# A change to a kernel

A Trainium2 kernel in Tile. Each change is traced through the code before it is run; then its result is given, and at the end why.

## The reference

~~~python
import jax, jax.numpy as jnp
from jax import lax
import numpy as np
D_MODEL = 2048
BATCH = 1
SEQ = 512
DEPTH = 1
CHUNK = 64
D_CONV = 1024
CONV_WIDTH = 31
N_HEADS = 16
HEAD_DIM = 64
D_ATTN = N_HEADS * HEAD_DIM
IDX_HEADS = 16
IDX_DIM = 64
TOPK_MAX = 256
Q_BLOCK = 128
N_BRANCH = 2
D_FF = -(-8 * D_MODEL // (3 * 256)) * 256
EPS = 1e-6
SZ_GLU = 2 * D_CONV
SZ_IQ = IDX_HEADS * IDX_DIM
SZ_GATE = N_BRANCH * D_MODEL
OFF_1 = SZ_GLU
OFF_2 = OFF_1 + D_ATTN
OFF_3 = OFF_2 + D_ATTN
OFF_4 = OFF_3 + D_ATTN
OFF_5 = OFF_4 + SZ_IQ
OFF_6 = OFF_5 + IDX_DIM
OFF_7 = OFF_6 + IDX_HEADS
D_IN = OFF_7 + SZ_GATE
kernel_name = "hybrid_conformer_dsa_block"
def rms_norm(x, g):
    xf = x.astype(jnp.float32)
    y = xf * lax.rsqrt(jnp.mean(xf * xf, axis=-1, keepdims=True) + EPS)
    return (y * g.astype(jnp.float32)).astype(x.dtype)
def layer_norm(x, g, b):
    xf = x.astype(jnp.float32)
    mu = jnp.mean(xf, axis=-1, keepdims=True)
    var = jnp.mean(jnp.square(xf - mu), axis=-1, keepdims=True)
    y = (xf - mu) * lax.rsqrt(var + EPS)
    return (y * g.astype(jnp.float32) + b.astype(jnp.float32)).astype(x.dtype)
def conv_branch(u_glu, w_dw, b_dw, g_ln, b_ln, w_out):
    a, gt = jnp.split(u_glu, 2, axis=-1)
    u = a * jax.nn.sigmoid(gt)
    u = lax.conv_general_dilated(
        u, w_dw[:, None, :], window_strides=(1,),
        padding=[(CONV_WIDTH - 1, 0)],
        dimension_numbers=("NWC", "WIO", "NWC"),
        feature_group_count=D_CONV) + b_dw
    u = jax.nn.silu(layer_norm(u, g_ln, b_ln))
    return u @ w_out
def sparse_attn_branch(q, k, v, q_idx, k_idx, w_idx, w_out):
    B, S = q.shape[0], q.shape[1]
    topk = min(TOPK_MAX, S // 4)
    nblk = S // Q_BLOCK
    qb_all = q.reshape(B, nblk, Q_BLOCK, N_HEADS, HEAD_DIM).transpose(1, 0, 2, 3, 4)
    qi_all = q_idx.reshape(B, nblk, Q_BLOCK, IDX_HEADS, IDX_DIM).transpose(1, 0, 2, 3, 4)
    wi_all = w_idx.reshape(B, nblk, Q_BLOCK, IDX_HEADS).transpose(1, 0, 2, 3)
    k4 = k.reshape(B, S, N_HEADS, HEAD_DIM)
    v4 = v.reshape(B, S, N_HEADS, HEAD_DIM)
    k_idx_f = k_idx.astype(jnp.float32)
    key_chunk = jnp.arange(S) // CHUNK
    idx_scale = (IDX_DIM ** -0.5) * (IDX_HEADS ** -0.5)
    attn_scale = HEAD_DIM ** -0.5
    gather = jax.vmap(lambda t, i: t[i])
    def block(args):
        blk, qb, qib, wb = args
        pos = blk * Q_BLOCK + jnp.arange(Q_BLOCK)
        q_chunk = pos // CHUNK
        admissible = key_chunk[None, :] <= q_chunk[:, None]
        rel = jax.nn.relu(jnp.einsum("bqhd,bsd->bqhs", qib.astype(jnp.float32), k_idx_f))
        score = jnp.einsum("bqhs,bqh->bqs", rel, wb.astype(jnp.float32)) * idx_scale
        score = jnp.where(admissible[None], score, -jnp.inf)
        _, sel = lax.top_k(score, topk)
        valid = key_chunk[sel] <= q_chunk[None, :, None]
        k_sel = gather(k4, sel)
        v_sel = gather(v4, sel)
        logits = jnp.einsum("bqhd,bqkhd->bqhk", qb, k_sel).astype(jnp.float32) * attn_scale
        logits = jnp.where(valid[:, :, None, :], logits, -jnp.inf)
        p = jax.nn.softmax(logits, axis=-1).astype(v4.dtype)
        return jnp.einsum("bqhk,bqkhd->bqhd", p, v_sel)
    out = lax.map(block, (jnp.arange(nblk), qb_all, qi_all, wi_all))
    out = out.transpose(1, 0, 2, 3, 4).reshape(B, S, D_ATTN)
    return out @ w_out
def setup_inputs(seed: int = 0) -> dict:
    key = jax.random.key(seed)
    ks = jax.random.split(key, 20)
    f32 = jnp.float32
    def nrm(k, shape, fan_in, gain=1.0):
        return jax.random.normal(k, shape, f32) * (gain * fan_in ** -0.5)
    def ones_noise(k, shape):
        return 1.0 + 0.05 * jax.random.normal(k, shape, f32)
    L = DEPTH
    return {
        "x": jax.random.normal(ks[0], (BATCH, SEQ, D_MODEL), f32),
        "c": jax.random.normal(ks[1], (BATCH, D_MODEL), f32),
        "w_ada": nrm(ks[2], (L, D_MODEL, 6 * D_MODEL), D_MODEL, 0.5),
        "b_ada": 0.02 * jax.random.normal(ks[3], (L, 6 * D_MODEL), f32),
        "g_pre_mix": ones_noise(ks[4], (L, D_MODEL)),
        "w_in": nrm(ks[5], (L, D_MODEL, D_IN), D_MODEL),
        "w_dw": nrm(ks[6], (L, CONV_WIDTH, D_CONV), CONV_WIDTH),
        "b_dw": 0.02 * jax.random.normal(ks[7], (L, D_CONV), f32),
        "g_conv_ln": ones_noise(ks[8], (L, D_CONV)),
        "b_conv_ln": 0.02 * jax.random.normal(ks[9], (L, D_CONV), f32),
        "w_conv_out": nrm(ks[10], (L, D_CONV, D_MODEL), D_CONV),
        "w_attn_out": nrm(ks[11], (L, D_ATTN, D_MODEL), D_ATTN),
        "w_o": nrm(ks[12], (L, D_MODEL, D_MODEL), D_MODEL),
        "g_post_mix": ones_noise(ks[13], (L, D_MODEL)),
        "g_pre_ffn": ones_noise(ks[14], (L, D_MODEL)),
        "w_gate": nrm(ks[15], (L, D_MODEL, D_FF), D_MODEL),
        "w_up": nrm(ks[16], (L, D_MODEL, D_FF), D_MODEL),
        "w_down": nrm(ks[17], (L, D_FF, D_MODEL), D_FF),
        "g_post_ffn": ones_noise(ks[18], (L, D_MODEL)),
    }
def reference(x, c, w_ada, b_ada, g_pre_mix, w_in, w_dw, b_dw, g_conv_ln, b_conv_ln,
              w_conv_out, w_attn_out, w_o, g_post_mix, g_pre_ffn, w_gate, w_up, w_down,
              g_post_ffn):
    c_act = jax.nn.silu(c)
    for l in range(DEPTH):
        mod = c_act @ w_ada[l] + b_ada[l]
        sh1, sc1, gt1, sh2, sc2, gt2 = jnp.split(mod[:, None, :], 6, axis=-1)
        h = rms_norm(x, g_pre_mix[l]) * (1.0 + sc1) + sh1
        proj = h @ w_in[l]
        u_glu, q, k, v, qi, ki, wi, gates = jnp.split(
            proj, [OFF_1, OFF_2, OFF_3, OFF_4, OFF_5, OFF_6, OFF_7], axis=-1)
        y_conv = conv_branch(u_glu, w_dw[l], b_dw[l], g_conv_ln[l], b_conv_ln[l], w_conv_out[l])
        y_attn = sparse_attn_branch(q, k, v, qi, ki, wi, w_attn_out[l])
        g = jax.nn.sigmoid(gates.astype(jnp.float32)).astype(x.dtype)
        g_conv, g_attn = jnp.split(g, 2, axis=-1)
        mixed = (g_conv * y_conv + g_attn * y_attn) @ w_o[l]
        x = x + gt1 * rms_norm(mixed, g_post_mix[l])
        h = rms_norm(x, g_pre_ffn[l]) * (1.0 + sc2) + sh2
        f = (jax.nn.silu(h @ w_gate[l]) * (h @ w_up[l])) @ w_down[l]
        x = x + gt2 * rms_norm(f, g_post_ffn[l])
    return x
_drawn_inputs = setup_inputs
def setup_inputs(seed=0):
    import zlib
    import numpy as np
    out = dict(_drawn_inputs(seed))
    spreads = {}
    factors = {'b_dw': 5.749,
     'g_conv_ln': 3.823,
     'b_conv_ln': 8.0,
     'g_post_mix': 3.674,
     'g_pre_ffn': 2.867,
     'g_post_ffn': 4.09}
    for name, (base, spread) in spreads.items():
        noise = np.random.default_rng([zlib.crc32(name.encode()), seed]).standard_normal(out[name].shape)
        drawn = base * np.exp(spread * noise) if base else spread * noise
        out[name] = __import__('jax').numpy.asarray(drawn.astype(out[name].dtype))
    for name, factor in factors.items():
        out[name] = (out[name] * factor).astype(out[name].dtype)
    return out
~~~

## The kernel

This version passes the check below. Parts that the changes do not touch are left out, as marked.

~~~python
from contextlib import ExitStack
import concourse.bass as bass
import concourse.tile as tile
from concourse import mybir
from concourse.masks import make_identity
from concourse._compat import with_exitstack
F32 = mybir.dt.float32
F32R = mybir.dt.float32r
BF16 = mybir.dt.bfloat16
AF = mybir.ActivationFunctionType
ALU = mybir.AluOpType
P = 128
D = 2048
S = 512
KT = D // P
NB = S // P
DC = 1024
DA = 1024
HEADS = 16
HD = 64
CW = 31
TOPK = 128
FF = 5632
EPS = 1e-6
OFF_Q = 2048
OFF_K = 3072
OFF_V = 4096
OFF_QI = 5120
OFF_GA = 6224
OFF_GB = 8272
NEG = -3.0e38
USED = -3.4e38
AHEAD = 4000
BEHIND = 1200
SPLIT = 2
GATE_AT = 0
BRIDGE = 3
LAG = (4, 6)
SIDE_G = (5, 10)
SIDE_Y = (0, 3, 5, 8, 10, 13)
SIDE_O = (1, 4, 7, 10)
SIDE_BEHIND = 1000
@with_exitstack
def block_kernel(ctx: ExitStack, tc, x, c, w_ada, b_ada, g_pre_mix, w_in, w_dw, b_dw,
                 g_conv_ln, b_conv_ln, w_conv_out, w_attn_out, w_o, g_post_mix,
                 g_pre_ffn, w_gate, w_up, w_down, g_post_ffn, out):
    nc = tc.nc
    x, out = x[0], out[0]
    w_ada, w_in, w_conv_out, w_attn_out, w_o, w_gate, w_up, w_down = (
        w[0] for w in (w_ada, w_in, w_conv_out, w_attn_out, w_o, w_gate, w_up, w_down))
    def rows(w):
        return w.rearrange("(t p) n -> p t n", p=P)
    ada_r, win_r, wc_r, wa_r, wo_r, wg_r, wu_r, wd_r = (
        rows(w) for w in (w_ada, w_in, w_conv_out, w_attn_out, w_o, w_gate, w_up, w_down))
    const = ctx.enter_context(tc.tile_pool(name="const", bufs=1))
    big = ctx.enter_context(tc.tile_pool(name="big", bufs=1))
    front = ctx.enter_context(ExitStack())
    mid = ctx.enter_context(ExitStack())
    wp = mid.enter_context(tc.tile_pool(name="wp", bufs=3))
    wk = front.enter_context(tc.tile_pool(name="wk", bufs=1, side="right"))
    uk = front.enter_context(tc.tile_pool(name="uk", bufs=1, side="right"))
    ps = ctx.enter_context(tc.tile_pool(name="ps", bufs=1, space=bass.MemoryType.PSUM))
    dram = ctx.enter_context(tc.tile_pool(name="dram", bufs=1, space=bass.MemoryType.DRAM))
    def big_a(name, dt):
        return big.tile([P, 8192], dt, tag="A", bufs=2, name=name)
    def two_halves(name, dt):
        return [big.tile([P, 4096], dt, tag=t, name=name) for t in ("Ta", "Tb")]
    def three_parts(name, dt):
        return [big.tile([P, n], dt, tag=t, name=name)
                for t, n in (("Za", 4096), ("Zb", 2560), ("Zc", 1536))]
    def pair(name):
        return ps.tile([P, 2, 512], F32, tag="M", bufs=2, name=name)
    def single(name):
        return ps.tile([P, 512], F32, tag="S", bufs=4, name=name)
    def work(name, dt=F32, n=512):
        return wk.tile([P, n], dt, tag="work", bufs=6, name=name)
    def chan(name):
        return uk.tile([P, S + CW - 1], F32, tag="u", bufs=11, name=name)
    def tiny(name, n):
        return wk.tile([P, n], F32, tag="tiny", bufs=8, name=name)
    def load(parts):
        raw = wp.tile([P, 1024], F32, tag="raw", name="raw")
        used = 0
        for src, n in parts:
            dst = raw[:, used:used + n]
            if len(src.shape) == 3:
                dst = dst.rearrange("p (a b) -> p a b", a=src.shape[1])
            elif len(src.shape) == 4:
                dst = dst.rearrange("p (a b c) -> p a b c", a=src.shape[1], b=src.shape[2])
            nc.sync.dma_start(dst, src)
            used += n
        return raw, used
    def halves(hi, lo, src):
        nc.scalar.activation(hi, src, AF.Copy)
        nc.vector.tensor_sub(lo, src, hi.bitcast(F32))
    def weights(parts):
        with tc.high_priority(offset=AHEAD):
            raw, n = load(parts)
            hi = wp.tile([P, 1024], F32R, tag="hi", name="whi")
            lo = wp.tile([P, 1024], F32R, tag="lo", name="wlo")
            halves(hi[:, :n], lo[:, :n], raw[:, :n])
        return hi, lo
    def mm3(o, sh, sl, mh, ml, start, stop):
        nc.tensor.matmul(o, sh, mh, start=start, stop=False)
        nc.tensor.matmul(o, sh, ml, start=False, stop=False)
        nc.tensor.matmul(o, sl, mh, start=False, stop=stop)
    slot, due = [0], {}
    def at(n, f):
        due.setdefault(n, []).append(f)
    def tick():
        for f in due.pop(slot[0], ()):
            f()
        slot[0] += 1
    ident = const.tile([P, P], F32, name="ident")
    make_identity(nc, ident)
    ones = const.tile([P, P], F32, name="ones")
    nc.vector.memset(ones, 1.0)
    mhalf = const.tile([P, 4], F32, name="mhalf")
    nc.vector.memset(mhalf, -0.5)
    def rstd(dst, ss, n, cols):
        nc.vector.tensor_scalar(dst, ss, 1.0 / n, EPS, op0=ALU.mult, op1=ALU.add)
        nc.gpsimd.tensor_tensor(dst, dst, mhalf[:, :cols], ALU.pow)
    row_a, row_b = work("row_a"), work("row_b")
    taps = w_dw[0].rearrange("t (j p) -> (t j) p", p=P)
    nc.sync.dma_start(row_a[96:112, :P], c[0].rearrange("(r p) -> r p", p=P))
    for dst, src in ((row_a[0:96, :P], b_ada[0]), (row_a[112:128, :P], g_pre_mix[0]),
                     (row_b[0:16, :P], g_pre_ffn[0]), (row_b[16:24, :P], g_conv_ln[0]),
                     (row_b[24:32, :P], b_conv_ln[0]), (row_b[32:40, :P], b_dw[0])):
        nc.scalar.dma_start(dst, src.rearrange("(r p) -> r p", p=P))
    nc.scalar.dma_start(row_b[0:124, 128:256], taps[0:124])
    nc.scalar.dma_start(row_b[0:124, 256:384], taps[124:248])
    col_a = const.tile([P, P], F32, name="col_a")
    col_b = const.tile([P, 40], F32, name="col_b")
    wdw = const.tile([P, 248], F32, name="wdw")
    tp = single("tp_small")
    nc.tensor.transpose(tp[:, 0:128], row_a[:, :P], ident)
    nc.tensor.transpose(tp[:, 128:168], row_b[0:40, :P], ident[:40, :40])
    nc.tensor.transpose(tp[:, 168:292], row_b[0:124, 128:256], ident[:124, :124])
    nc.tensor.transpose(tp[:, 292:416], row_b[0:124, 256:384], ident[:124, :124])
    nc.vector.tensor_copy(col_a, tp[:, 0:128])
    nc.vector.tensor_copy(col_b, tp[:, 128:168])
    nc.vector.tensor_copy(wdw, tp[:, 168:416])
    g1c = col_a[:, 112:128]
    g2c = col_b[:, 0:16]
    gcc, bcc, bdc = col_b[:, 16:24], col_b[:, 24:32], col_b[:, 32:40]
    cs = const.tile([P, KT], F32, name="cs")
    nc.scalar.activation(cs, col_a[:, 96:112], AF.Silu)
    nc.vector.tensor_scalar_add(col_a[:, 16:32], col_a[:, 16:32], 1.0)
    nc.vector.tensor_scalar_add(col_a[:, 64:80], col_a[:, 64:80], 1.0)
    scale1 = const.tile([P, KT], F32, name="scale1")
    shift1 = const.tile([P, KT], F32, name="shift1")
    scale2, shift2 = scale1, shift1
    def col_sum(acc, n, pieces, vec, raw_tile):
        t = 0
        for parts in pieces:
            raw = raw_tile()
            used = 0
            for src in parts:
                m = src.shape[1] * src.shape[2]
                nc.sync.dma_start(raw[:, used:used + m].rearrange("p (a b) -> p a b", a=src.shape[1]), src)
                used += m
            for i in range(used // n):
                w = raw[:, i * n:(i + 1) * n]
                a = acc[:, i * n:(i + 1) * n]
                if t == i:
                    nc.vector.tensor_scalar_mul(a, w, vec[:, t:t + 1])
                else:
                    nc.vector.scalar_tensor_tensor(a, w, vec[:, t:t + 1], a, ALU.mult, ALU.add)
                t += 1
    def ada_side(which, c0, place=None):
        acc = place("acc")[:, :512] if place else uk.tile([P, 512], F32, tag="acc", bufs=2, name="acc")
        o = which * D + c0
        col_sum(acc, 512, [[ada_r[:, t:t + 1, o:o + 512]] for t in range(KT)], cs,
                lambda: chan("ada_raw"))
        return acc
    def ada_cols(acc, n, dst):
        for j in range(n // P):
            for o in range(0, 512, n):
                nc.tensor.matmul(dst[:, j:j + 1], acc[:, o + j * P:o + (j + 1) * P], ones[:, 0:1],
                                 start=o == 0, stop=o + n == 512)
    xnT = [v.rearrange("p (k s) -> p k s", s=S)[:, k] for v in three_parts("xnT", F32)
           for k in range(v.shape[1] // S)]
    xh = [v.rearrange("p (b d) -> p b d", b=2) for v in two_halves("xw", F32)]
    xw = [v[:, b] for v in xh for b in range(2)]
    x_rows = x.rearrange("(b p) d -> p b d", p=P)
    def first_load(k0, n):
        cs_ = slice(k0 * P, k0 * P + n)
        for i in range(2):
            nc.sync.dma_start(xh[i][:, :, cs_], x_rows[:, 2 * i:2 * i + 2, cs_])
    def first_turn(k0, n):
        for k in range(k0, k0 + n // P):
            tpx = single("tpx")
            for b in range(NB):
                nc.tensor.transpose(tpx[:, b * P:(b + 1) * P], xw[b][:, k * P:(k + 1) * P], ident)
            nc.scalar.activation(xnT[k], tpx, AF.Copy)
    def first_norm():
        r4 = tiny("r4", 4)
        for b in range(NB):
            nc.scalar.activation(xw[b], xw[b], AF.Square, accum_out=r4[:, b:b + 1])
        rstd(r4, r4, D, NB)
        return r4
    def norm_row(r4):
        rp = single("rp")
        for b in range(NB):
            nc.tensor.transpose(rp[:, b * P:(b + 1) * P], r4[:, b:b + 1].to_broadcast([P, P]), ident)
        rt = idx[:, 3584:4096]
        nc.scalar.activation(rt, rp, AF.Copy)
        return rt
    h_hi = big_a("h_hi", F32R).rearrange("p (k s) -> p k s", k=KT)
    h_lo = big_a("h_lo", F32R).rearrange("p (k s) -> p k s", k=KT)
    st = [pair("st0"), pair("st1")]
    st = [st[0][:, 0], st[0][:, 1], st[1][:, 0], st[1][:, 1], single("st2"), single("st3"),
          single("st4")]
    def first_sums(k0, n):
        acc = work("ada_acc")
        o = D + k0 * P
        per = 512 // n
        col_sum(acc, n, [[ada_r[:, t:t + per, o:o + n]] for t in range(0, KT, per)], cs,
                lambda: chan("ada_raw"))
        return acc
    def first_inputs(acc, k0, n):
        ac, m = single("ac"), n // P
        ada_cols(acc, n, ac)
        nc.vector.tensor_add(scale1[:, k0:k0 + m], ac[:, 0:m], col_a[:, 16 + k0:16 + m + k0])
        nc.vector.tensor_mul(scale1[:, k0:k0 + m], scale1[:, k0:k0 + m], g1c[:, k0:k0 + m])
        for k in range(k0, k0 + m):
            nc.scalar.activation(xnT[k], xnT[k], AF.Copy, scale=scale1[:, k:k + 1])
            halves(h_hi[:, k], h_lo[:, k], xnT[k])
    def first_weights(k0, n):
        got = []
        for k in range(k0, k0 + n // P):
            raw, m = load([(win_r[:, k, OFF_QI + 256:OFF_GA], OFF_GA - OFF_QI - 256)])
            whi = wp.tile([P, 1024], F32R, tag="hi", name="whi")
            wlo = wp.tile([P, 1024], F32R, tag="lo", name="wlo")
            halves(whi[:, :m], wlo[:, :m], raw[:, :m])
            got.append((k, m, whi, wlo))
        return got
    def first_products(got):
        for k, n, whi, wlo in got:
            for j, o in enumerate(st):
                m = min(P, n - j * P)
                mm3(o[:m], whi[:, j * P:j * P + m], wlo[:, j * P:j * P + m],
                    h_hi[:, k], h_lo[:, k], k == 0, k == KT - 1)
    def shift_sums(c0):
        acc = work("ada_acc")
        col_sum(acc, 512, [[ada_r[:, t:t + 1, c0:c0 + 512]] for t in range(KT)], cs,
                lambda: chan("ada_raw"))
        yield
        ac = single("ac")
        ada_cols(acc, 512, ac)
        k0 = c0 // P
        nc.vector.tensor_add(shift1[:, k0:k0 + 4], ac[:, 0:4], col_a[:, k0:k0 + 4])
        yield
    shifts = [shift_sums(c0) for c0 in range(0, D, 512)]
    got = None
    for k0 in range(0, KT, 2):
        cut = (k0, 256)
        first_load(*cut)
        acc = first_sums(*cut)
        first_turn(*cut)
        first_inputs(acc, *cut)
        new = first_weights(*cut) if k0 == 14 else None
        if new:
            next(shifts[0])
        if got:
            first_products(got)
        got = new or first_weights(*cut)
    r4 = first_norm()
    first_products(got)
    for n, g in enumerate(shifts):
        if n:
            next(g)
        next(g)
    idx = big.tile([P, 4096], F32, tag="Ta", name="idx")
    qiT = idx[:, 0:3072].rearrange("p (t s) -> p t s", t=8)
    wiT = idx[:, 3072:3584]
    idx_s = big.tile([P, 4096], F32R, tag="Tb", name="idx_s")
    ki_hi, ki_lo = idx_s[:, 0:512], idx_s[:, 512:1024]
    for j in range(6):
        nc.scalar.activation(qiT[:, 2 + j], st[j][:, P:], AF.Copy)
    nc.scalar.activation(wiT[0:80], st[6][0:80], AF.Copy)
    def proj_pair(parts_of, klen, sh, sl, name):
        pm = pair(name)
        for k0 in range(0, klen, 4):
            whi, wlo = weights(parts_of(k0))
            for kk in range(4):
                k = k0 + kk
                for j in range(2):
                    lo_col = parts_of.col(kk, j)
                    mm3(pm[:, j], whi[:, lo_col:lo_col + P], wlo[:, lo_col:lo_col + P],
                        sh[:, k], sl[:, k], k == 0, k == klen - 1)
                tick()
        return pm
    class Adjacent:
        def __init__(self, w, c0):
            self.w, self.c0 = w, c0
        def __call__(self, k0):
            return [(self.w[:, k0:k0 + 4, self.c0:self.c0 + 256], 1024)]
        def col(self, kk, j):
            return kk * 256 + j * P
    class Apart:
        def __init__(self, *srcs):
            self.srcs = srcs
        def __call__(self, k0):
            return [(w[:, k0:k0 + 4, c0:c0 + P], 512) for w, c0 in self.srcs]
        def col(self, kk, j):
            return j * 512 + kk * P
    pm = proj_pair(Adjacent(win_r, OFF_QI), KT, h_hi, h_lo, "qi01")
    for j in range(2):
        nc.scalar.activation(qiT[:, j], pm[:, j, P:], AF.Copy)
    rt = norm_row(r4)
    early = []
    for i in range(2):
        pm = proj_pair(Apart((win_r, i * P), (win_r, DC + i * P)), KT, h_hi, h_lo, "glu")
        pre = [chan("u"), chan("gate")[:, :S]]
        nc.vector.memset(pre[0][:, :CW - 1], 0.0)
        nc.scalar.activation(pre[0][:, CW - 1:], pm[:, 0], AF.Copy)
        nc.scalar.activation(pre[1], pm[:, 1], AF.Copy)
        early.append(pre)
    for k in range(KT):
        nc.vector.tensor_mul(xnT[k], xnT[k], rt)
        nc.scalar.activation(xnT[k], xnT[k], AF.Identity, bias=shift1[:, k:k + 1])
        halves(h_hi[:, k], h_lo[:, k], xnT[k])
    ssf = const.tile([P, NB, 4], F32, name="ssf")
    corr = ssf.rearrange("p a b -> p (a b)")
    def corr_unit(q, cols):
# ... lines 327 to 330 left out
        yield
        ac = single("ac")
        for j in range(0, n, P):
            m = min(P, n - j)
            nc.tensor.matmul(ac[:m, j // P:j // P + 1], acc[:, j:j + m], ones[:, 0:1],
                             start=True, stop=True)
        m = min(P, n)
# ... lines 338 to 341 left out
    wi = const.tile([P, NB, 16], F32, name="wi")
    def correct_index():
# ... lines 344 to 348 left out
        halves(ki_hi, ki_lo, wiT)
        wps = single("wps")
        for b in range(NB):
            nc.tensor.transpose(wps[:, b * 16:(b + 1) * 16], wi_s[0:16, b * P:(b + 1) * P],
                                ident[:16, :16])
        nc.scalar.activation(wi.rearrange("p b h -> p (b h)"), wps[:, :64], AF.Copy,
                             scale=(HD ** -0.5) * (HEADS ** -0.5))
    qi_z = big.tile([P, 4096], F32R, tag="Za", name="qi_z")
    qk_s = big.tile([P, 2560], F32R, tag="Zb", name="qk_s")
# ... lines 358 to 360 left out
    keep = big.tile([P, 1536], F32, tag="Zc", name="keep")
# ... lines 362 to 366 left out
    nc.vector.memset(bias[0][0:64, 64:128], NEG)
    def stacked(dst, src, r0):
        here, there = slice(r0, r0 + 64), slice(64 - r0, 128 - r0)
        nc.scalar.activation(dst[here], src[here], AF.Copy)
        nc.vector.tensor_sub(dst[there], src[here], dst[here].bitcast(F32))
    qi_s = [idx_s[:, 1024 + i * 384:1408 + i * 384] for i in range(8)]
    qi_s += [qi_z[:, i * 384:(i + 1) * 384] for i in range(8)]
    def split_index(t):
        q = qiT[:, t]
        nc.vector.tensor_mul(q, q, rt[:, P:])
        nc.scalar.activation(q, q, AF.Identity, bias=corr[:, t:t + 1])
        for i in range(2):
            stacked(qi_s[2 * t + i], q, 64 * i)
    def score_head(b, h):
        n = (b + 1) * P
        r0 = (h % 2) * 64
        sp = single("score")
        cols = slice((b - 1) * P, b * P)
        nc.tensor.matmul(sp[:, :n], qi_s[h][:, cols], ki_hi[:, :n], start=True, stop=False)
        nc.tensor.matmul(sp[:, :n], qi_s[h][r0:r0 + 64, cols], ki_lo[r0:r0 + 64, :n],
                         start=False, stop=True)
        rel = work("rel")
# ... lines 389 to 394 left out
    def pick_start(b):
        nc.vector.memset(bias[b][0:64, b * P + 64:(b + 1) * P], NEG)
    def pick_round(b):
        m8 = tiny("m8", 8)
        nc.vector.max(m8, bias[b])
        nc.vector.match_replace(bias[b], m8, bias[b], USED)
    def pick_end(b):
        nc.vector.tensor_scalar(bias[b], bias[b], USED, NEG, op0=ALU.not_equal, op1=ALU.mult)
# ... lines 403 to 411 left out
    def conv(i):
        with tc.high_priority(offset=-BEHIND):
            conv_now(i)
    def conv_now(i):
        acc = chan("conv")
        u = u_t[i]
        nc.vector.tensor_scalar(acc[:, :S], u[:, 0:S], wdw[:, i:i + 1], bdc[:, i:i + 1],
                                op0=ALU.mult, op1=ALU.add)
        for t in range(1, CW):
            nc.vector.scalar_tensor_tensor(acc[:, :S], u[:, t:t + S],
                                           wdw[:, t * 8 + i:t * 8 + i + 1], acc[:, :S],
                                           ALU.mult, ALU.add)
        conv_t[i] = acc[:, :S]
    done = [0]
    def some_scores(part, parts):
        upto = len(scoring) * part // parts
        for f, *a in scoring[done[0]:upto]:
            f(*a)
        done[0] = upto
    def some_picks(part, parts):
        n = len(picks)
        for f, *a in picks[n * (part - 1) // parts:n * part // parts]:
            f(*a)
# ... lines 435 to 455 left out
    def late_gate(e):
        u, gate = early[e]
        val = u[:, CW - 1:]
        nc.vector.tensor_mul(val, val, rt)
        nc.vector.tensor_mul(gate, gate, rt)
        nc.scalar.activation(gate, gate, AF.Sigmoid, bias=corr[:, 14 + e:15 + e])
        nc.vector.scalar_tensor_tensor(val, val, corr[:, 12 + e:13 + e], gate, ALU.add, ALU.mult)
        u_t[e] = u
    def project_qk(j):
        pm = proj_pair(Apart((win_r, OFF_Q + j * P), (win_r, OFF_K + j * P)), KT, h_hi, h_lo, "qkp")
        for i in range(2):
            rows_ = slice(64 * i, 64 * i + 64)
            stacked(q_s[i], pm[:, 0], 64 * i)
            for r0 in (0, 64):
                nc.scalar.activation(k_hi[i][r0:r0 + 64], pm[rows_, 1], AF.Copy)
            nc.vector.tensor_sub(k_lo[rows_], pm[rows_, 1], k_hi[i][rows_].bitcast(F32))
# ... lines 472 to 474 left out
    vv = big.tile([P, NB, 1024], F32, tag="Za", name="vv")
    for g in range(2):
        pv = pair("v_p")
        banks = [pv[:, 0], pv[:, 1], single("v_s"), single("v_s")]
        for k0 in range(0, KT, 2):
            whi, wlo = weights([(win_r[:, k0:k0 + 2, OFF_V + g * 512:OFF_V + (g + 1) * 512], 1024)])
# ... lines 481 to 483 left out
                    mm3(banks[b], h_hi[:, k, b * P:(b + 1) * P], h_lo[:, k, b * P:(b + 1) * P],
                        whi[:, kk * 512:(kk + 1) * 512], wlo[:, kk * 512:(kk + 1) * 512],
                        k == 0, k == KT - 1)
        for b in range(NB):
            nc.scalar.activation(vv[:, b, g * 512:(g + 1) * 512], banks[b], AF.Copy)
        if g == GATE_AT:
            next(corrs[3])
            late_gate(0)
            late_gate(1)
        some_picks(1 + g, 2)
        conv(6 + g)
    att_d = dram.tile([P, 8, S], F32, name="att_d")
    def attend(base, j):
        for u in range(8):
            b, i = u // 2, u % 2
            st_ = {}
            def first(b=b, i=i, st_=st_):
                n, r0 = (b + 1) * P, i * 64
                lg = single("lg")
                cols = slice(b * P, (b + 1) * P)
                nc.tensor.matmul(lg[:, :n], q_s[i][:, cols], k_hi[i][:, :n], start=True, stop=False)
                nc.tensor.matmul(lg[:, :n], q_s[i][r0:r0 + 64, cols], k_lo[r0:r0 + 64, :n],
                                 start=False, stop=True)
                pr = work("pr")
                sm = tiny("sm", 4)
                nm, rs, rr = sm[:, 0:1], sm[:, 1:2], sm[:, 2:3]
                nc.vector.tensor_tensor_reduce(pr[:, :n], lg[:, :n], bias[b], -(HD ** -0.5),
                                               3.4e38, ALU.add, ALU.min, nm)
                nc.scalar.activation(pr[:, :n], pr[:, :n], AF.Exp, bias=nm, scale=-1.0,
                                     accum_out=rs)
                nc.vector.reciprocal(rr, rs)
                nc.scalar.activation(pr[:, :n], pr[:, :n], AF.Copy, scale=rr)
                st_.update(pr=pr)
            def second(b=b, st_=st_):
                n = (b + 1) * P
                pt = single("pt")
                for kb in range(b + 1):
                    ks = slice(kb * P, (kb + 1) * P)
                    nc.tensor.transpose(pt[:, ks], st_["pr"][:, ks], ident)
                pT = work("pT")
                nc.scalar.activation(pT[:, :n], pt[:, :n], AF.Copy)
                st_["pT"] = pT
            def third(b=b, i=i, st_=st_):
                h = 2 * j + i
                if i == 0:
                    outs[j, b] = single("po")
                po = outs[j, b][:, :P]
                for kb in range(b + 1):
                    nc.tensor.matmul(po[i * HD:(i + 1) * HD], vv[:, kb, h * HD:(h + 1) * HD],
                                     st_["pT"][:, kb * P:(kb + 1) * P], start=kb == 0, stop=kb == b)
                if i == 1:
                    o = work("o")
                    nc.scalar.activation(o[:, :P], outs.pop((j, b))[:, :P], AF.Copy)
                    nc.sync.dma_start(att_d[:, j, b * P:(b + 1) * P], o[:, :P])
            s0 = base + 2 * u
            at(s0, first)
            at(s0 + LAG[0], second)
            at(s0 + LAG[1], third)
    outs = {}
    def layer_norm():
        tot = work("tot")
        nc.vector.tensor_add(tot, conv_t[0], conv_t[1])
        for i in range(2, 8):
            nc.vector.tensor_add(tot, tot, conv_t[i])
        mp = single("mp")
        nc.tensor.matmul(mp, ones, tot, start=True, stop=True)
        mean = work("mean")
        nc.scalar.activation(mean, mp, AF.Copy, scale=1.0 / DC)
        sqs = work("sqs")
        for i in range(8):
            nc.vector.tensor_sub(conv_t[i], conv_t[i], mean)
            sq = work("sq") if i else sqs
            nc.scalar.activation(sq, conv_t[i], AF.Square)
            if i:
                nc.vector.tensor_add(sqs, sqs, sq)
        yield
        vp = single("vp")
        for b in range(NB):
            nc.tensor.matmul(vp[:, b:b + 1], sqs[:, b * P:(b + 1) * P], ones[:, 0:1],
                             start=True, stop=True)
        nc.vector.tensor_copy(lnv, vp[:, :NB])
        rstd(lnv, lnv, DC, NB)
        yield
        rp = single("rp")
        for b in range(NB):
            nc.tensor.transpose(rp[:, b * P:(b + 1) * P], lnv[:, b:b + 1].to_broadcast([P, P]), ident)
        rb = work("rb")
        nc.scalar.activation(rb, rp, AF.Copy)
        for i in range(8):
            nc.vector.tensor_mul(conv_t[i], conv_t[i], rb)
            nc.scalar.activation(conv_t[i], conv_t[i], AF.Silu, bias=bcc[:, i:i + 1],
                                 scale=gcc[:, i:i + 1])
        yield
    lnv = const.tile([P, NB], F32, name="lnv")
    base = slot[0]
    for j in range(8):
        attend(base + 16 * j, j)
    for j in range(1, 8):
        project_qk(j)
        if j < 3:
            conv(j - 1)
        if j == 6:
            norm = layer_norm()
            for n in (0, 10):
                at(slot[0] + n, lambda: next(norm))
    def quarter(j, t):
        return (2, 1, 0, 3)[2 * j + t]
    def weight_sums(f):
        a21, a11, a22, a12, s1, s2, s3, s4 = f
        nc.vector.tensor_add(s1, a21, a22)
        nc.vector.tensor_sub(s2, s1, a11)
        nc.vector.tensor_sub(s3, a11, a21)
        nc.vector.tensor_sub(s4, a12, s2)
    def two(v):
        return v.rearrange("p (a s) -> p a s", a=2)
    def winograd(steps, inputs, ya, yb, spare):
        b11, b21, b22, t1, t2, t3, t4 = inputs
        m, sa, sb = pair("wg"), single("wg_a"), single("wg_b")
        half = (slice(0, 256), slice(256, 512))
        prods = ((2, b21, m[:, 0, half[0]], True, False), (4, t2, m[:, 0, half[1]], False, True),
# ... lines 604 to 616 left out
    sig_d = dram.tile([P, KT, 4, 256], F32, name="sig_d")
    def gates(g):
        pm = proj_pair(Adjacent(win_r, OFF_GA + g * 256), KT, h_hi, h_lo, "gate")
        for j in range(2):
            sg = work("sgate")
            nc.scalar.activation(sg, pm[:, j], AF.Sigmoid)
            for t in range(2):
                nc.sync.dma_start(sig_d[:, g, quarter(j, t)], sg[:, t * 256:(t + 1) * 256])
    sum1 = big.tile([P, 4096], F32R, tag="Tb", name="sum1").rearrange("p (a i s) -> p a i s", a=2, i=8)
    sum2, sum4 = [], []
    def first_sum(i):
        e = work("even")
        nc.vector.tensor_add(e, h_hi[:, 2 * i].bitcast(F32), h_lo[:, 2 * i].bitcast(F32))
        nc.vector.tensor_sub(e[:, :256], e[:, 256:], e[:, :256])
        halves(sum1[:, 0, i], sum1[:, 1, i], e[:, :256])
# ... lines 632 to 644 left out
    def third_sum(i):
        ks = slice(2 * i, 2 * i + 2)
        e = work("third")
        nc.vector.tensor_add(two(e), h_hi[:, ks, 256:].bitcast(F32), h_lo[:, ks, 256:].bitcast(F32))
        nc.vector.tensor_sub(e[:, :256], e[:, 256:], e[:, :256])
        halves(h_hi[:, 2 * i, 256:], h_lo[:, 2 * i, 256:], e[:, :256])
# ... lines 651 to 660 left out
    wsum = big.tile([P, 4096], F32, tag="Ta", name="wsum")[:, :2048]
    wsum = wsum.rearrange("p (b q n c) -> p b q n c", b=2, q=2, n=4)
    sum_turn = [0]
    def narrow_steps(c0):
        for p in range(4):
            with tc.high_priority(offset=AHEAD):
# ... lines 667 to 672 left out
                for q in range(2):
                    hi = wp.tile([P, 8, P], F32R, tag="hi", name="whi")
                    lo = wp.tile([P, 8, P], F32R, tag="lo", name="wlo")
# ... lines 676 to 680 left out
    post_g = {}
    def ada_cols_unit(which, c0, dst, g=None, place=None):
        acc = ada_side(which, c0, place)
        yield
        ac = single("ac2")
        ada_cols(acc, 512, ac)
        k0 = c0 // P
        nc.vector.tensor_add(dst[:, k0:k0 + 4], ac[:, 0:4], col_a[:, which * 16 + k0:which * 16 + k0 + 4])
        if g is not None:
            nc.vector.tensor_mul(dst[:, k0:k0 + 4], dst[:, k0:k0 + 4], g[:, k0:k0 + 4])
        yield
    def ada_row_unit(which, c0, gain):
        acc = ada_side(which, c0)
        br = chan("br")
        nc.sync.dma_start(br[0:1, :512], b_ada[:, which * D + c0:which * D + c0 + 512])
        nc.vector.tensor_add(acc[0:1, :], acc[0:1, :], br[0:1, :512])
        gt = chan("gt")
        nc.sync.dma_start(gt[:, :512], gain[0:1, c0:c0 + 512].to_broadcast([P, 512]))
        yield
        bp = single("bp")
        nc.tensor.matmul(bp, ones, acc, start=True, stop=True)
        nc.vector.tensor_mul(gt[:, :512], gt[:, :512], bp)
        post_g[which, c0 // 512] = gt[:, :512]
        yield
    side = [ada_row_unit(2, q * 512, g_post_mix) for q in range(4)]
    side += [ada_cols_unit(4, q * 512, scale2, g2c) for q in range(4)]
    side += [ada_cols_unit(3, q * 512, shift2, place=(None, work, chan, chan)[q]) for q in range(4)]
    begun = []
    def side_start():
        with tc.high_priority(offset=-SIDE_BEHIND):
            next(side[0])
        begun.append(side.pop(0))
    def side_end(all_=False):
        while len(begun) > (0 if all_ else 1):
            next(begun.pop(0))
# ... lines 716 to 719 left out
    for g in range(BRIDGE, KT):
# ... lines 721 to 723 left out
        for j in range(2):
            nc.scalar.activation(y[j], y[j], AF.Sigmoid)
            nc.sync.dma_start(sig_d[:, g, 2 * j:2 * j + 2], two(y[j]))
        if g == BRIDGE:
            next(norm)
# ... lines 729 to 731 left out
    def split_rows(name):
        return big_a(name, F32R).rearrange("p (a k s) -> p a k s", a=2, k=8)
    branch = (split_rows("zz"), split_rows("att_s"))
    for i in range(8):
        v = chan("att")[:, :S]
        nc.sync.dma_start(v, att_d[:, i])
        halves(branch[0][:, 0, i], branch[0][:, 1, i], conv_t[i])
        halves(branch[1][:, 0, i], branch[1][:, 1, i], v)
# ... lines 740 to 744 left out
    def sigmas(n):
        sg = []
        for g in (n // 2, 8 + n // 2):
            v = work("sigma")
            if n % 2:
                nc.sync.dma_start(two(v), sig_d[:, g, 0:4:3])
            else:
                for t in range(2):
                    nc.sync.dma_start(v[:, t * 256:(t + 1) * 256], sig_d[:, g, quarter(0, t)])
            sg.append(v)
        return sg
    waiting = [sigmas(0), sigmas(1)]
    for n in range(KT):
        sg = waiting.pop(0)
        pm = pair("y")
        src = Apart((wc_r, n * P), (wa_r, n * P))
        for k0 in range(0, 8, 4):
            whi, wlo = weights(src(k0))
            for kk in range(4):
                k = k0 + kk
                for j in range(2):
                    cc = src.col(kk, j)
                    mm3(pm[:, j], whi[:, cc:cc + P], wlo[:, cc:cc + P], branch[j][:, 0, k],
                        branch[j][:, 1, k], k == 0, k == 7)
# ... lines 769 to 778 left out
    def h2_parts(parts):
        return [v.rearrange("p (o i s) -> p o i s", o=2, s=256)[:, :, i] for v in parts
                for i in range(v.shape[1] // 512)]
    x1_d = dram.tile([P, NB, D], F32, name="x1_d")
    def w_o_half(t):
        mt = mts[t]
        pa, pb = pair("wo_a"), pair("wo_b")
        banks = [[pa[:, 0], pa[:, 1], pb[:, 0], pb[:, 1]], [single("wo_s") for _ in range(4)]]
        for k in range(KT):
            ws = [weights([(wo_r[:, k, q * 1024:(q + 1) * 1024], 1024)]) for q in range(2)]
# ... lines 789 to 798 left out
        for i in range(2):
            nc.sync.dma_start(pt[:, i, 1], x[(2 * t + i) * P:(2 * t + i + 1) * P])
        for i in range(2):
            for q in range(4):
# ... lines 803 to 808 left out
    def post_half(t, pt):
        for i in range(2):
# ... lines 811 to 821 left out
            for q in range(4):
# ... lines 823 to 827 left out
                nc.scalar.activation(jk, o[:, cs_], AF.Square, accum_out=ssb[:, q:q + 1])
            nc.sync.dma_start(x1_d[:, b], o)
            r2 = tiny("r2", 1)
            nc.vector.tensor_reduce(r2, ssb, axis=mybir.AxisListType.X, op=ALU.add)
            rstd(r2, r2, D, 1)
            nc.vector.tensor_scalar_mul(xr, o, r2)
    def h2_half(t, pt):
        kept = []
        for i in range(8):
            tp2 = single("tp2").rearrange("p (a s) -> p a s", a=2)
            if t:
                hh = pt[:, i // 4, 0, (i % 4) * 512:(i % 4 + 1) * 512]
# ... lines 840 to 842 left out
            for kk in range(2):
                for q in range(2):
                    nc.tensor.transpose(tp2[:, kk, q * P:(q + 1) * P],
                                        pt[:, q, 1, (2 * i + kk) * P:(2 * i + kk + 1) * P], ident)
            for kk in range(2):
                k = 2 * i + kk
# ... lines 849 to 853 left out
    GROUPS = FF // 256
    a_d = dram.tile([P, GROUPS, 4, 256], F32, name="a_d")
    def gate_up_half(g, t, act, between=()):
        between = list(between)
        pm = pair("ffh")
        for k0 in range(0, KT, 4):
            for side_, w in enumerate((wg_r, wu_r)):
                src = Adjacent(w, g * 256)
                whi, wlo = weights(src(k0))
                for kk in range(4):
                    k = k0 + kk
                    for j in range(2):
                        cc = src.col(kk, j)
                        mm3(pm[:, side_, j * 256:(j + 1) * 256], whi[:, cc:cc + P], wlo[:, cc:cc + P],
                            h2[t][0][k // 2][:, k % 2], h2[t][1][k // 2][:, k % 2],
# ... lines 869 to 874 left out
        for j in range(2):
            nc.sync.dma_start(a_d[:, g, quarter(j, t)], sl[:, j * 256:(j + 1) * 256])
    pt0 = w_o_half(0)
    post_half(0, pt0)
# ... lines 879 to 889 left out
    def new_sums():
        return big_a("sums", F32R).rearrange("p (a o i s) -> p a o i s", a=2, o=2, i=8)
# ... lines 892 to 900 left out
    gate_up_half(0, 1, work, [lambda i=i: halves(sums[1][:, 0, :, i], sums[1][:, 1, :, i], hh0[i])
                              for i in range(8)])
    front.close()
    ff = ctx.enter_context(tc.tile_pool(name="ff", bufs=1, side="right", reuse_waits="tile"))
    for g in range(1, SPLIT):
        gate_up_half(g, 1, lambda name: ff.tile([P, 512], F32, tag="half", name=name))
    mid.close()
    fx = ctx.enter_context(tc.tile_pool(name="fx", bufs=2, reuse_waits="tile"))
    def raw_form(shape, name):
        return ff.tile(shape, F32, tag="raw", bufs=3, name=name)
    turn = [0]
    def split_form(shape, name):
        turn[0] += 1
        return (ff if turn[0] % 3 == 1 else fx).tile(shape, F32R, tag="hl", name=name)
    b11, b21, b22 = (lambda a, i, t=t, o=o: h2[t][a][i][:, o] for t, o in ((0, 0), (0, 1), (1, 1)))
    t1, t2, t3, t4 = (lambda a, i, v=v, o=o: v[:, a, o, i] for v in sums for o in range(2))
    def wide_steps(w, g):
        for p in range(4):
            with tc.high_priority(offset=AHEAD):
                f = raw_form([P, 2, 8, P], "wraw")
                for q in range(2):
                    k0 = 4 * p + 2 * q
                    nc.sync.dma_start(f[:, q, 0:4].rearrange("p (k j) c -> p k (j c)", k=2),
                                      w[:, k0:k0 + 2, g * 256:(g + 1) * 256])
                weight_sums([f[:, :, q] for q in range(8)])
                hl = split_form([P, 2, 2, 7, P], "whl")
                halves(hl[:, 0], hl[:, 1], f[:, :, 1:8])
            yield [(2 * p + q, hl[:, 0, q], hl[:, 1, q]) for q in range(2)]
    def unit(w, g):
        y = fx.tile([P, 4, 256], F32, tag="y", name="y")
        winograd(wide_steps(w, g), (b11, b21, b22, t1, t2, t3, t4), y[:, 0:2], y[:, 2:4],
                 lambda: ff.tile([P, 512], F32, tag="half", name="p1")[:, :256])
        return y
    for g in range(SPLIT, GROUPS):
# ... lines 935 to 937 left out
        nc.vector.tensor_mul(yg, yg, yu)
        nc.sync.dma_start(a_d[:, g], yg)
    fo = big_a("fo", F32).rearrange("p (b d) -> p b d", b=NB)
    x1t = [v.rearrange("p (b d) -> p b d", b=2) for v in two_halves("x1t", F32)]
    for i in range(2):
        nc.sync.dma_start(x1t[i], x1_d[:, 2 * i:2 * i + 2])
    misc = big_a("misc", F32)
    junk = misc[:, 0:2048].rearrange("p (a s) -> p a s", a=4)
    gain, gate_acc = misc[:, 2048:4096], misc[:, 4096:6144]
    gate_raw = big.tile([P, 4096], F32, tag="Za", name="gate_raw")
    nc.sync.dma_start(gain, g_post_ffn.to_broadcast([P, D]))
    def gate_sums(t):
        raw = gate_raw[:, t % 2 * D:(t % 2 + 1) * D]
        if t < KT:
            nc.sync.dma_start(raw, ada_r[:, t, 5 * D:6 * D])
            if t == 0:
                nc.vector.tensor_scalar_mul(gate_acc, raw, cs[:, 0:1])
            else:
                nc.vector.scalar_tensor_tensor(gate_acc, raw, cs[:, t:t + 1], gate_acc,
                                               ALU.mult, ALU.add)
        else:
            nc.sync.dma_start(raw[0:1], b_ada[:, 5 * D:6 * D])
            nc.vector.tensor_add(gate_acc[0:1], gate_acc[0:1], raw[0:1])
    def gate_gain(half):
        bp = pair("bp")
        for e in range(2):
            q = 2 * half + e
            nc.tensor.matmul(bp[:, e], ones, gate_acc[:, q * 512:(q + 1) * 512], start=True, stop=True)
        g2 = gain[:, half * 1024:(half + 1) * 1024]
        nc.vector.tensor_mul(g2, g2, bp.rearrange("p a s -> p (a s)"))
    def down(cp):
        ms = [pair("dn") for _ in range(2)]
        banks = [[m[:, 0], m[:, 1]] for m in ms] + [[single("dn_s"), single("dn_s")] for _ in range(2)]
        held = []
        for k in range(2 * GROUPS):
            g, j = k // 2, k % 2
            with tc.high_priority(offset=AHEAD):
                raw = raw_form([P, 1536], "draw")
                nc.sync.dma_start(raw[:, :1024], wd_r[:, k, cp * 1024:(cp + 1) * 1024])
                for t in range(2):
                    nc.sync.dma_start(raw[:, 1024 + t * 256:1280 + t * 256], a_d[:, g, quarter(j, t)])
                hl = split_form([P, 2, 1536], "dhl")
                hi, lo = hl[:, 0], hl[:, 1]
# ... lines 981 to 1005 left out
    def finish(cp, b, bk):
# ... lines 1007 to 1014 left out
        if cp:
# ... lines 1016 to 1018 left out
            for e in range(4):
                es = slice(e * 512, (e + 1) * 512)
                nc.vector.scalar_tensor_tensor(fo[:, b, es], fo[:, b, es], r, x1t[b // 2][:, b % 2, es],
                                               ALU.mult, ALU.add)
                nc.sync.dma_start(out[b * P:(b + 1) * P, es], fo[:, b, es])
    rlast = const.tile([P, NB], F32, name="rlast")
    for cp in range(2):
        down(cp)
_INS = ["x", "c", "w_ada", "b_ada", "g_pre_mix", "w_in", "w_dw", "b_dw", "g_conv_ln", "b_conv_ln",
        "w_conv_out", "w_attn_out", "w_o", "g_post_mix", "g_pre_ffn", "w_gate", "w_up", "w_down",
        "g_post_ffn"]
def kernel(**inputs):
# ... lines 1031 to 1035 left out
    for name in _INS:
        a = _np.ascontiguousarray(inputs[name])
        arrays[f"in_{name}_dram"] = a
        args.append(nc.dram_tensor(f"in_{name}_dram", a.shape, mybir.dt.from_np(a.dtype),
                                   kind="ExternalInput").ap())
    args.append(nc.dram_tensor("out_0_dram", (1, S, D), F32, kind="ExternalOutput").ap())
# ... lines 1042 to 1046 left out
~~~

## The check

Each version is built for the chip and then run in the instruction-level simulator with its race detector on. The run must end, and the outputs must be finite and agree with the reference within bounds. A version can fail by a data race, a semaphore race, a deadlock, NaN or inf, wrong values, a read of memory that it has not written, or a refusal by the build. The simulator fills memory that was never written with NaN and refuses most reads of bytes that still belong to an earlier tile. Tile gives a tile its slot at its first write; tiles of one tag take their slots in the order in which the code first writes them, while other ready work may be reordered; a deadlock over slots is found when the kernel is built.

## Change 1, to the kernel above

~~~diff
--- before.py
+++ after.py
@@ -535,7 +535,7 @@
                     o = work("o")
                     nc.scalar.activation(o[:, :P], outs.pop((j, b))[:, :P], AF.Copy)
                     nc.sync.dma_start(att_d[:, j, b * P:(b + 1) * P], o[:, :P])
-            s0 = base + 2 * u
+            s0 = base + 2 * u + 2
             at(s0, first)
             at(s0 + LAG[0], second)
             at(s0 + LAG[1], third)
~~~

### Trace

1. The diff has one hunk, in `attend`: `s0 = base + 2 * u` becomes `s0 = base + 2 * u + 2`. It moves the keys under which `first`, `second` and `third` enter `due`. No tile, tag, bank, shape or DMA is changed. Indirectly it moves reads of `q_s`, `k_hi`, `k_lo`, `bias` and `vv`, and first writes of `work`, `tiny` and `single` tiles.

2. Slot arithmetic. `tick()` pops `due[slot[0]]`, runs the callbacks, then adds one. `proj_pair` with `klen` = KT = 16 ticks once per `kk`, 4 x 4 = 16 times. `base = slot[0]` is taken just before `attend(base + 16 * j, j)` for j = 0..7, and the loop `for j in range(1, 8): project_qk(j)` follows. So project_qk(1) spans base+0..base+15, project_qk(4) spans base+48..base+63, and project_qk(7) spans base+96..base+111.

3. Where the operands are written. In `project_qk(j)`, after `proj_pair` returns, `stacked(q_s[i], pm[:, 0], 64 * i)`, the copies into `k_hi[i][r0:r0 + 64]` and the subtraction into `k_lo[rows_]` run. These writes are therefore traced after the 16th tick of that call. The views are indexed by `i` only, never by `j`: one set serves all head pairs. The lines allocating them (358-360) are left out, but the printed writer and reader use the same indices.

4. Old schedule, for reference. Unit u of pair j had `first` at base+16j+2u, so for j = 0 at base+0, 2, ..., 14. All lie inside project_qk(1), before it overwrites pair 0. The last had one tick to spare. `second` and `third` at +4 and +6 may fall later, since they read only `pr`, `pT` and `vv`.

5. New schedule, first trip. Pair 0: u = 0 at base+2, u = 3 at base+8, u = 6 at base+14, u = 7 at base+16. Does base+16 still see pair 0? project_qk(1) ends its ticks at base+15, then writes pair 1 into `q_s`, `k_hi`, `k_lo`. Slot base+16 is the first tick of project_qk(2). So `first` for u = 7 issues matmuls on `q_s[1][:, cols]` and `k_hi[1][:, :n]` holding pair 1. It does not see pair 0.

6. Middle trip. Pair 3, u = 7: base+48+14+2 = base+64, the first tick of project_qk(5), after project_qk(4) stored pair 4. Pair 6, u = 7: base+112, after project_qk(7) stored pair 7. Pair 7 has no successor; its u = 7 falls at base+128 and reads its own data, provided later phases tick that far. The driver lines (651-660) are left out, so that tail stays unread.

7. Which results are touched? u = 7 gives b = 3, i = 1. `third` takes h = 2j+1 and `vv[:, kb, h * HD:...]`, the right V, but `pr` comes from the queries and keys of head 2j+3. Heads 1, 3, 5, 7, 9, 11, 13 for rows 384..511 get another head's softmax weights, stored to `att_d[:, j, 384:512]`.

8. Could this be a race or an unwritten read instead? The tiles are written under their own names, and dependencies are tracked in traced order, so the matmul waits for the pair j+1 write. The read is ordered, initialised and finite. `bias[3]` is shared by all heads, so the mask is still valid and the exponent stays finite.

9. Slots in `work` (6), `tiny` (8) and `S` (4). All events shift by an even 2, and units are 2 apart. At base+96 the old code ran a `first`, a `second` and a `third` before `next(norm)`; the new code also runs three, (5,7), (5,5) and (5,4). The mix of live tiles around layer_norm is the same kind, with `pr` live for 4 slots and `pT` for 2. `outs[j, b]` is still created by i = 0 two slots before i = 1 pops it. No slot cycle appears.

10. Size of the error. Different head weights over up to 512 keys are essentially unrelated to the right ones, so seven of sixteen head outputs are wrong in a quarter of the rows. They pass through `w_attn_out`, the gate and `w_o`. The conv branch is larger and dilutes this to a rough few per cent of `mixed` in those rows, which the post-norm gain of about 3.7 carries into x. That is far above rounding, though the bound is not printed.

11. Weighing. One certain fault on every schedule: the u = 7 logits use the next pair's queries and keys. Nothing found stops the build or run earlier. The forecast is finite but wrong values; the remaining doubt is the looseness of the bound.

Verdict before the run: it gives wrong values (chance of passing: 5 in 100).

### Result

The version gave wrong values.

~~~text
output 0 (1, 512, 2048): relative error 2.189e-02 (under 2e-2 is asked for); farthest at (0, 493, 719): 2.9665966033935547 for 3.8069944381713867
~~~

## Trying a fix

Step 5 found this fault. The farthest element, row 493, lies in the rows 384 to 511 that step 7 names; the error 2.189e-02 exceeds the 2e-2 asked for. Only u = 7 must stay at or before base + 15, so capping `s0` keeps the later start.

~~~diff
--- before.py
+++ after.py
@@ -536,5 +536,5 @@
                     nc.scalar.activation(o[:, :P], outs.pop((j, b))[:, :P], AF.Copy)
                     nc.sync.dma_start(att_d[:, j, b * P:(b + 1) * P], o[:, :P])
-            s0 = base + 2 * u + 2
+            s0 = min(base + 2 * u + 2, base + 15)
             at(s0, first)
             at(s0 + LAG[0], second)
~~~

Unit 6 keeps base + 14, and unit 7 runs at base + 15, whose callbacks are traced before `project_qk` stores the next pair. The new risk is crowding: seconds fall at 18 and 19, thirds at 20 and 21. At most five `work` tiles then live, `sqs` included, against six buffers. `outs` is still made before it is popped. The tail past project_qk(7) rests on left-out lines, but ends one slot earlier than in the failing run. Chance of passing: 94 in 100.

The patched version passed the check.

The pass confirms that the cap cures the fault; the patched version was not run on a chip. The cause's "Only u = 7 must stay" is wrong: every unit has that limit while a next pair follows, and u = 7 alone broke it. Unit 7 gives up one of its two slots of delay; capping only `at(s0, first)` would keep its later callbacks. The forecast on the tail guesses at left-out lines.

## Why change 1 failed

The rule comes from the code: operands that one set of tiles holds for all head pairs must be read before the next pair is stored. Before the change, the start slots alone protected these reads, since ordered tiles say nothing about which pair they hold. A chip would be harmed too, since correctly synchronised instructions still compute with the wrong pair; this is not run on a chip.

The trace in hindsight. The forecast was right. Step 5 decided it, with base+14+2 = base+16 against ticks ending at base+15; step 7's seven heads and 128 rows recount correctly. Step 10 is a guess in part: "The conv branch is larger" is measured nowhere, and the width "up to 512 keys" is only that of the logits, since `TOPK = 128` limits the selected keys; "essentially unrelated" is not measured either, and both heads weigh the same selected keys, because `bias[3]` is shared. The result settles its doubt about the bound, but narrowly: the error exceeds it by under a tenth. Storage of pair 0 and the slots after `project_qk(7)` rest on left-out lines, as does the claim in step 6 that pair 7's last unit reads its own data; the pass of the patched version, whose last unit starts one slot earlier, does not test that slot.

To carry over. When a callback on a slot schedule is delayed, compute the slot of its last unit and compare it with the slot at which the operands shared by all iterations are overwritten: automatic ordering keeps such a late read orderly, yet it reads the next iteration's data.
